# A change to a kernel

A Trainium2 kernel in raw Bass. Each change is traced through the code before it is run; then its result is given, and at the end why.

## The inputs

From the reference program:

~~~python
D_MODEL = 1024
BATCH = 1
SEQ = 256
DEPTH = 2
CHUNK = 64
Q_BLOCK = 128
SPARSE_Q_BLOCK = 64
D_MIX = D_MODEL
D_A = D_MIX // 2
D_B = D_MIX - D_A
HEAD_DIM = 64
A_HEADS = D_A // HEAD_DIM
B_HEADS = D_B // (2 * HEAD_DIM)
B_VDIM = 2 * HEAD_DIM
IDX_HEADS = 4
IDX_DIM = 64
TOPK_MAX = 256
ROPE_THETA = 500000.0
ROT_DIM = HEAD_DIM // 4
EPS = 1e-6
D_PLE = 256
NEG_INF = -1e30
D_IN = 3 * D_A + IDX_HEADS * IDX_DIM + IDX_DIM + IDX_HEADS + D_A + 4 * D_B
kernel_name = "hybrid_dsa_diffattn_sandwich_ple"
_drawn_inputs = setup_inputs
def setup_inputs(seed: int = 0) -> dict:
    key = jax.random.key(seed)
    ks = jax.random.split(key, 14)
    f32 = jnp.float32
    def nrm(k, shape, scale):
        return jax.random.normal(k, shape, f32) * scale
    return {
        "x": nrm(ks[0], (BATCH, SEQ, D_MODEL), 1.0),
        "p": nrm(ks[1], (DEPTH, BATCH, SEQ, D_PLE), 1.0),
        "pre_norm_g": 1.0 + nrm(ks[2], (DEPTH, D_MODEL), 0.02),
        "w_in": nrm(ks[3], (DEPTH, D_MODEL, D_IN), D_MODEL ** -0.5),
        "w_out": nrm(ks[4], (DEPTH, D_MIX, D_MODEL), D_MIX ** -0.5),
        "post_norm_g": 1.0 + nrm(ks[5], (DEPTH, D_MODEL), 0.02),
        "lambda_q1": nrm(ks[6], (DEPTH, HEAD_DIM), 0.1),
        "lambda_k1": nrm(ks[7], (DEPTH, HEAD_DIM), 0.1),
        "lambda_q2": nrm(ks[8], (DEPTH, HEAD_DIM), 0.1),
        "lambda_k2": nrm(ks[9], (DEPTH, HEAD_DIM), 0.1),
        "subln_g": 1.0 + nrm(ks[10], (DEPTH, B_VDIM), 0.02),
        "w_ple_gate": nrm(ks[11], (DEPTH, D_MODEL, D_MODEL), D_MODEL ** -0.5),
        "w_ple_proj": nrm(ks[12], (DEPTH, D_PLE, D_MODEL), D_PLE ** -0.5),
        "ple_norm_g": 1.0 + nrm(ks[13], (DEPTH, D_MODEL), 0.02),
    }
def setup_inputs(seed=0):
    import zlib
    import numpy as np
    out = dict(_drawn_inputs(seed))
    spreads = {}
    factors = {}
    for name, (base, spread) in spreads.items():
        noise = np.random.default_rng([zlib.crc32(name.encode()), seed]).standard_normal(out[name].shape)
        drawn = base * np.exp(spread * noise) if base else spread * noise
        out[name] = __import__('jax').numpy.asarray(drawn.astype(out[name].dtype))
    for name, factor in factors.items():
        out[name] = (out[name] * factor).astype(out[name].dtype)
    return out
~~~

## The kernel

This version passes the check below. Parts that the changes do not touch are left out, as marked.

~~~python
import math
from contextlib import ExitStack
import concourse.bass as bass
from concourse import mybir
DEPTH, SEQ, D_MODEL, D_PLE = 2, 256, 1024, 256
P = 128
NB = SEQ // P
KT = D_MODEL // P
HEAD = 64
CHUNK = 64
TOPK = min(256, SEQ // 4)
D_HALF = D_MODEL // 2
A_HEADS, B_HEADS, IDX_HEADS = 8, 4, 4
ROT = HEAD // 4
EPS = 1e-6
NEG = -1e30
INADMISSIBLE = -1e38
TAKEN = -3e38
IDX_W = IDX_HEADS * HEAD + HEAD + IDX_HEADS
N = 512
_sizes = [D_HALF, D_HALF, D_HALF, IDX_HEADS * HEAD, HEAD, IDX_HEADS, D_HALF, D_HALF, D_HALF, D_HALF, D_HALF]
_off = [sum(_sizes[:i]) for i in range(len(_sizes))]
COL = dict(QA=_off[0], KA=_off[1], VA=_off[2], IDX=_off[3], GA=_off[6], QB=_off[7], KB=_off[8], VB=_off[9],
           GB=_off[10])
KU = 2
IN_CHUNKS = ["IDX", "QB", "KB", "VB", "QA", "KA", "VA", "GA", "GB"]
UNITS = [("PLE", n, 0, KU, N) for n in range(2)]
for _c in IN_CHUNKS:
    UNITS += [(_c, 0, k, KU, IDX_W if _c == "IDX" else N) for k in range(0, KT, KU)]
for _c in ("WO", "WG"):
    UNITS += [(_c, n, k, KU, N) for n in range(2) for k in range(0, KT, KU)]
U = len(UNITS)
FIRST = {}
for _i, _u in enumerate(UNITS):
    FIRST.setdefault(_u[0], _i)
LAST_OF = {(_u[0], _u[1]): _i for _i, _u in enumerate(UNITS)}
UQ = KT // KU
B0_ORDER = [("PLE", 0), ("PLE", 1)] + [(c, 0) for c in IN_CHUNKS] + [("WO", 0), ("WO", 1), ("WG", 0), ("WG", 1)]
RAW_SLOTS, SLOTS = 5, 11
START = [1, 2, 5, 6, 7, 11, 12, 13, 15, 17, 19]
UE = KU * N
def layer_steps(L):
    out = []
    def mms(chunk, order, side):
        for i, (u, b) in enumerate(order):
            out.append(("mm", FIRST[chunk] + u, b))
            out.extend(side.get(i, ()))
    both = [(u, b) for u in range(UQ) for b in range(NB)]
    one = lambda b, n=UQ: [(u, b) for u in range(n)]
    ple = [(n, b) for n in range(2) for b in range(NB)]
    t8 = lambda src, b: [("t8", src, b, 0), ("t8", src, b, 1)]
    if L == 0:
        out += [("pT", 0), ("pre", 0, 0)]
        mms("PLE", ple, {0: [("pre", 1, 0)], 2: t8("h", 0), 3: t8("h", 1)})
        mms("IDX", both, {})
        mms("QB", both, {3: [("TI", 0)], 5: [("D", 0)], 6: [("D", 1)]})
    else:
        mms("PLE", ple, {0: [("ple0", 1, 1, L - 1)] + t8("h", 0), 2: [("ple1", 1, L - 1)]})
        mms("IDX", one(0), {0: [("pre", 1, L)]})
        mms("QB", one(0), {1: t8("h", 1)})
        mms("IDX", one(1), {})
        mms("QB", one(1), {1: [("TI", 0)], 2: [("D", 0)], 3: [("D", 1)]})
    mid = [[] for _ in range(6 * len(both))]
    placed = [(0, ("TI", 1)), (1, ("T", "QB", 0)), (2, ("D", 2)), (3, ("D", 3)), (4, ("T", "QB", 1)), (5, ("lam",)),
              (10, ("T", "KB", 0)), (12, ("T", "KB", 1)), (26, ("T", "QA", 0)), (28, ("T", "QA", 1)),
              (34, ("T", "KA", 0)), (36, ("T", "KA", 1))]
    placed += [(i, ("S", n)) for n, i in enumerate([11, 13, 15, 17, 19, 21, 35, 36, 37, 38, 40, 42])]
    placed += [(i, ("E", n)) for n, i in enumerate([11, 13, 15, 17, 19, 21, 35, 36, 37, 38, 40, 42])]
    placed += [(i, ("R", n)) for n, i in enumerate([12, 14, 16, 18, 20, 22, 37, 38, 39, 40, 42, 44])]
    placed += [(i, ("PT", n)) for n, i in enumerate([17, 21, 25, 37, 38, 40, 41, 42, 44])]
    placed += [(i, ("PV", n)) for n, i in enumerate([18, 23, 26, 40, 41, 42, 43, 44, 46])]
    placed += [(19, ("hv", 0)), (21, ("hn", 0)), (27, ("hv", 1)), (29, ("hn", 1))]
    placed += [(i, ("topk", 0, r)) for r, i in enumerate([1, 2, 3, 4, 5, 6, 7, 8])]
    placed += [(i, ("topk", 1, r)) for r, i in enumerate([9, 24, 25, 26, 27, 29, 31, 32])]
    rank = {"PV": 1, "PT": 2, "T": 3, "TI": 3, "D": 3, "S": 4, "E": 4.5, "hv": 5, "hn": 6, "R": 7, "topk": 8, "lam": 9}
    for i, step in sorted(placed, key=lambda q: (q[0], rank[q[1][0]], q[1][1:])):
        mid[i].append(step)
    for c, chunk in enumerate(["KB", "VB", "QA", "KA", "VA", "GA"]):
        mms(chunk, both, dict(enumerate(mid[c * len(both):(c + 1) * len(both)])))
    mms("GB", one(0), {})
    mms("GB", one(1), {2: t8("y", 0)})
    mms("WO", one(0, 2 * UQ), {4: t8("y", 1) + [("post0", 0, 0)]})
    mms("WO", one(1, 2 * UQ), {0: [("post0", 0, 1)], 1: [("post1", 0)], 4: [("post0", 1, 0)],
                               5: t8("x", 0) + ([("pT", L + 1)] if L + 1 < DEPTH else [])})
    mms("WG", one(0, 2 * UQ), {0: [("post0", 1, 1)], 1: [("post1", 1)], 4: [("ple0", 0, 0, L)], 5: t8("x", 1)})
    mms("WG", one(1, 2 * UQ), {0: [("ple0", 0, 1, L)], 1: [("ple1", 0, L)],
                               3: [("pre", 0, L + 1)] if L + 1 < DEPTH else [], 4: [("ple0", 1, 0, L)]})
    if L + 1 == DEPTH:
        out += [("ple0", 1, 1, L), ("ple1", 1, L)]
    return out
def all_steps():
    steps = [(L, s) for L in range(DEPTH) for s in layer_steps(L)]
    last_use = {}
    for pos, (L, s) in enumerate(steps):
        if s[0] == "mm":
            last_use[L * U + s[1]] = pos
    high, low = [[] for _ in steps], [[] for _ in steps]
    at = 0
    for g in range(DEPTH * U):
        at = max(at, START[g] if g < SLOTS else last_use[g - SLOTS] + 1)
        high[at].append(g)
        low[at + (g >= SLOTS)].append(g)
    return steps, high, low
def build(nc, x, p, pre_norm_g, w_in, w_out, post_norm_g, lambda_q1, lambda_k1, lambda_q2, lambda_k2, subln_g,
          w_ple_gate, w_ple_proj, ple_norm_g, rope, out):
    fp32, f32r, bf16 = mybir.dt.float32, mybir.dt.float32r, mybir.dt.bfloat16
    ALU, ACT, AX = mybir.AluOpType, mybir.ActivationFunctionType, mybir.AxisListType
    STEPS, HIGH, LOW = all_steps()
    ctx = ExitStack()
    with ctx:
        def sb(name, shape, dt=fp32):
            return ctx.enter_context(nc.sbuf_tensor(name, shape, dt))
        def sem(name):
            return ctx.enter_context(nc.semaphore(name))
        raw = sb("raw", [P, RAW_SLOTS, UE])
        w_hi = sb("w_hi", [P, SLOTS, UE], f32r)
        w_lo = sb("w_lo", [P, SLOTS, UE], f32r)
        resid = sb("resid", [P, NB, D_MODEL])
        work = sb("work", [P, NB, D_MODEL])
        act_hi = sb("act_hi", [P, NB, KT, P], f32r)
        act_lo = sb("act_lo", [P, NB, KT, P], f32r)
        p_raw = sb("p_raw", [P, NB, D_PLE])
        p_hi = sb("p_hi", [P, NB, D_PLE // P, P], f32r)
        p_lo = sb("p_lo", [P, NB, D_PLE // P, P], f32r)
        emb = sb("emb", [P, NB, D_MODEL])
        v_all = sb("v_all", [P, NB, 2, D_HALF])
        z_idx = v_all[:, :, 0, 0:6 * HEAD]
        gate = sb("gate", [P, NB, D_HALF])
        qT = [sb("qT_b", [P, 4, SEQ]), sb("qT_a", [P, 4, SEQ])]
        kT = sb("kT", [P, 4, SEQ])
        y_mix = [[qT[g][:, :, b * P:(b + 1) * P] for b in range(NB)] for g in range(2)]
        probs = sb("probs", [P, 4, N])
        pT = sb("pT", [P, 3, 4, P])
        idxT = pT[:, 0:2, :, :].rearrange("p a t q -> p (a t q)")[:, 0:3 * SEQ].rearrange("p (j t) -> p j t", j=3)
        score = [sb("score0", [P, P]), sb("score1", [P, SEQ])]
        sel_mask = [sb("sel_mask0", [P, P], bf16), sb("sel_mask1", [P, SEQ], bf16)]
        causal = sb("causal", [P, CHUNK], bf16)
        ident = sb("ident", [P, P])
        ident16 = sb("ident16", [P, P], bf16)
        g_norm = sb("g_norm", [P, D_MODEL])
        g_ple = sb("g_ple", [P, D_MODEL])
        g_sub = sb("g_sub", [P, P])
        lam_in = sb("lam_in", [P, 4, HEAD])
        lam_s = sb("lam_s", [P, 2])
        lam_e = sb("lam_e", [P, 2])
        neg_lam = sb("neg_lam", [P, 1])
        rot_tab = sb("rot_tab", [P, NB, 2 * ROT])
# ... lines 148 to 158 left out
        rstd = sb("rstd", [P, 3, NB])
# ... lines 160 to 163 left out
        minus_half = sb("minus_half", [P, B_HEADS])
        proj = [ctx.enter_context(nc.psum_tensor(f"proj{i}", [P, N], fp32)) for i in range(4)]
        sc = [ctx.enter_context(nc.psum_tensor(f"sc{i}", [P, N], fp32)) for i in range(2)]
        tr = ctx.enter_context(nc.psum_tensor("tr", [P, N], fp32))
        pv = ctx.enter_context(nc.psum_tensor("pv", [P, N], fp32))
# ... lines 169 to 171 left out
        b0_done = sem("b0_done")
# ... lines 173 to 175 left out
        rope_in, gpost_in, gple_in, small_in = (sem(n) for n in ("rope_in", "gpost_in", "gple_in", "small_in"))
        const_done = sem("const_done")
        sq_done = [sem(f"sq_done{i}") for i in range(3)]
        var_done = [sem(f"var_done{i}") for i in range(3)]
        rstd_done = [sem(f"rstd_done{i}") for i in range(3)]
        h_done, x1_done, x2_done = sem("h_done"), sem("x1_done"), sem("x2_done")
# ... lines 182 to 194 left out
        wo_scaled, wg_sig, e_done = sem("wo_scaled"), sem("wg_sig"), sem("e_done")
        lam_sum, lam_exp, lam_done = sem("lam_sum"), sem("lam_exp"), sem("lam_done")
        dve_chain, pool_chain = sem("dve_chain"), sem("pool_chain")
        stored = sem("stored")
        def bank_of(chunk, n, b):
            if chunk == "PLE":
                return 2 * (1 - n) + b
            if chunk in ("WO", "WG"):
                return (2 if b == 0 else 0) + n
            return 2 * (IN_CHUNKS.index(chunk) % 2) + b
        def wait_sum(eng, L, chunk, n, b):
            if b == 0:
                eng.wait_ge(b0_done, L * len(B0_ORDER) + B0_ORDER.index((chunk, n)) + 1)
            else:
                eng.wait_ge(unit_used, L * U + LAST_OF[chunk, n] + 1)
        Z_ORDER = ["QB", "KB", "QA", "KA"]
        def z_view(chunk, b):
            half = Z_ORDER.index(chunk) % 2
            return work[:, b, half * N:(half + 1) * N]
        tr_steps = [s for s in layer_steps(0) if s[0] in ("TI", "T", "PT")]
        TRN = len(tr_steps)
        def tr_index(L, s):
            return L * TRN + tr_steps.index(s) + 1
        def s_task(i):
            g, r = divmod(i, 6)
            if r < 2:
                return g, 0, list(range(r, 8, 2)), P
            q, odd = divmod(r - 2, 2)
            return g, 1, [4 * q + odd, 4 * q + odd + 2], SEQ
        def pt_task(n):
            si = [0, 2, 4, 6, 7, 8, 9, 10, 11][n]
            g, b, maps, keys = s_task(si)
            return g, b, [(m // 2 if g == 0 else m, kt, si, j * keys + kt * P)
                          for j, m in enumerate(maps) for kt in range(b + 1)]
        PT_OF_S = {}
# ... lines 230 to 232 left out
        PV_GROUP = [(0, 0, [0]), (0, 1, [1, 2]), (1, 0, [3, 4]), (1, 1, [5, 6, 7, 8])]
        T8_BASE = dict(h=0, y=4, x=8)
        def t8_index(kind, b, half):
            return T8_BASE[kind] + 2 * b + half
        block = ctx.enter_context(nc.Block())
        @block.sync
        def _(sp):
            sp.dma_start(p_raw[:, :, :], p[0, 0].rearrange("(b p) d -> p b d", p=P)).then_inc(p_in[0], 16)
            for g in range(DEPTH * U):
                L, u = divmod(g, U)
                chunk, n, k0, nk, cols = UNITS[u]
                if chunk == "PLE":
                    src = w_ple_proj[L, :, n * N:(n + 1) * N]
                elif chunk == "WO":
                    src = w_out[L, k0 * P:(k0 + nk) * P, n * N:(n + 1) * N]
                elif chunk == "WG":
                    src = w_ple_gate[L, k0 * P:(k0 + nk) * P, n * N:(n + 1) * N]
                else:
                    src = w_in[L, k0 * P:(k0 + nk) * P, COL[chunk]:COL[chunk] + cols]
                if g >= RAW_SLOTS:
                    sp.wait_ge(lo_done, g - RAW_SLOTS + 1)
                sp.dma_start(raw[:, g % RAW_SLOTS, 0:nk * cols].rearrange("p (k n) -> p k n", k=nk),
                             src.rearrange("(k p) n -> p k n", p=P)).then_inc(raw_in[g % RAW_SLOTS], 16)
            for i in range(2 * NB):
                b, n = divmod(i, 2)
                sp.wait_ge(x2_done, (DEPTH - 1) * 4 + i + 1)
                sp.dma_start(out[0, b * P:(b + 1) * P, n * N:(n + 1) * N], resid[:, b, n * N:(n + 1) * N])\
                    .then_inc(stored, 16)
            sp.wait_ge(stored, 16 * 2 * NB)
        @block.gpsimd
        def _(pool):
            chain = [0]
            def link(ins):
                chain[0] += 1
                ins.then_inc(pool_chain, 1)
                pool.wait_ge(pool_chain, chain[0])
            def bcast(vec):
                return vec.partition_broadcast(P)
            def load_p(L):
                pool.dma_start(p_raw[:, :, :], p[L, 0].rearrange("(b p) d -> p b d", p=P)).then_inc(p_in[L], 16)
            def load_small(L):
                for i, v in enumerate((lambda_q1, lambda_q2, lambda_k1, lambda_k2)):
                    pool.dma_start(lam_in[:, i, :], bcast(v[L, :])).then_inc(small_in, 16)
                pool.dma_start(g_sub[:, :], bcast(subln_g[L, :])).then_inc(small_in, 16)
            link(nc.gpsimd.memset(ident[:, :], 0.0))
            link(nc.gpsimd.affine_select(out=ident[:, :], in_=ident[:, :], compare_op=ALU.not_equal, fill=1.0, base=0,
                                         pattern=[[-1, P]], channel_multiplier=1))
            nc.gpsimd.tensor_copy(ident16[:, :], ident[:, :]).then_inc(const_done, 1)
            link(nc.gpsimd.memset(causal[:, :], 0.0))
            nc.gpsimd.memset(causal[0:CHUNK, :], NEG).then_inc(const_done, 1)
            link(nc.gpsimd.memset(minus_half[:, :], -0.5))
            rot_user = [None]
            def rope_rows(view, heads, b, done, value):
                if rot_user[0]:
                    pool.wait_ge(*rot_user[0])
                rot_user[0] = (done, value)
                lo_half, hi_half = view[:, :, 0:ROT // 2], view[:, :, ROT // 2:ROT]
                def table(t, cols):
                    return t[:, b:b + 1, cols].to_broadcast([P, heads, cols.stop - cols.start])
                nc.gpsimd.tensor_tensor(rot_a[:, 0:heads, :], view[:, :, 0:ROT], table(cos2, slice(0, ROT)), ALU.mult)
                nc.gpsimd.tensor_tensor(rot_b[:, 0:heads, 0:ROT // 2], hi_half, table(sin2, slice(0, ROT // 2)),
                                        ALU.mult)
                link(nc.gpsimd.tensor_tensor(rot_b[:, 0:heads, ROT // 2:ROT], lo_half,
                                             table(sin2, slice(ROT // 2, ROT)), ALU.mult))
                nc.gpsimd.tensor_tensor(view[:, :, 0:ROT], rot_a[:, 0:heads, :], rot_b[:, 0:heads, :],
                                        ALU.add).then_inc(done, 1)
            def inv_sqrt(i, L, b):
                pool.wait_ge(var_done[i], L * 2 + b + 1)
                nc.gpsimd.tensor_tensor(rstd[:, i, b:b + 1], var[:, i, b:b + 1], minus_half[:, 0:1],
                                        ALU.pow).then_inc(rstd_done[i], 1)
            for pos, (L, s) in enumerate(STEPS):
# ... lines 304 to 333 left out
                if kind == "t8" and s[1:] == ("h", 1, 1):
                    pool.wait_ge(h_done, L * 2 + 2)
                    pool.dma_start(g_norm[:, :], bcast(post_norm_g[L, :])).then_inc(gpost_in, 16)
                    if L == 0:
                        load_small(0)
                        pool.dma_start(g_ple[:, :], bcast(ple_norm_g[0, :])).then_inc(gple_in, 16)
                if kind == "post1" and s[1] == 1 and L + 1 < DEPTH:
                    pool.wait_ge(x1_done, L * 2 + 2)
                    pool.dma_start(g_norm[:, :], bcast(pre_norm_g[L + 1, :])).then_inc(gpre_in[L + 1], 16)
                    load_small(L + 1)
                if kind == "ple1" and s[1] == 1 and s[2] + 1 < DEPTH:
                    pool.wait_ge(x2_done, s[2] * 4 + 4)
                    pool.dma_start(g_ple[:, :], bcast(ple_norm_g[s[2] + 1, :])).then_inc(gple_in, 16)
        @block.scalar
        def _(act):
            def copy(dst, src, scale=1.0):
                return nc.scalar.activation(dst, src, ACT.Copy, scale=scale)
            def square_resid(L, b):
                nc.scalar.activation(work[:, b, :], resid[:, b, :], ACT.Square, scale=D_MODEL ** -0.5,
                                     accum_out=ssq[:, 0, b, 0:1]).then_inc(sq_done[0], 1)
            for b in range(NB):
                act.dma_start(resid[:, b, :], x[0, b * P:(b + 1) * P, :]).then_inc(x_in[b], 16)
                if b == 0:
                    act.dma_start(rot_tab[:, :, :], rope.rearrange("(b p) r -> p b r", p=P)).then_inc(rope_in, 16)
                    act.dma_start(g_norm[:, :], pre_norm_g[0, :].partition_broadcast(P)).then_inc(gpre_in[0], 16)
            for pos, (L, s) in enumerate(STEPS):
                for g in HIGH[pos]:
                    nk, cols = UNITS[g % U][3:]
                    act.wait_ge(raw_in[g % RAW_SLOTS], 16 * (g // RAW_SLOTS + 1))
                    if g >= SLOTS:
                        act.wait_ge(unit_used, g - SLOTS + 1)
                    copy(w_hi[:, g % SLOTS, 0:nk * cols], raw[:, g % RAW_SLOTS, 0:nk * cols]).then_inc(hi_done, 1)
                kind = s[0]
                if kind == "mm":
                    chunk, n, k0, nk, cols = UNITS[s[1]]
                    b = s[2]
                    if s[1] != LAST_OF[chunk, n] or chunk in ("WO", "WG"):
                        continue
                    ps = proj[bank_of(chunk, n, b)]
                    wait_sum(act, L, chunk, n, b)
                    if chunk == "PLE":
                        if L > 0:
                            act.wait_ge(e_done, (L - 1) * 4 + 2 * b + n + 1)
                        copy(emb[:, b, n * N:(n + 1) * N], ps[:, :]).then_inc(ple_out, 1)
                    elif chunk == "IDX":
                        nqk = 5 * HEAD
                        copy(z_idx[:, b, 0:nqk], ps[:, 0:nqk])
                        copy(z_idx[:, b, nqk:nqk + HEAD], ps[:, 4 * HEAD:nqk])
                        copy(w_idx[:, b, :], ps[:, nqk:nqk + IDX_HEADS], IDX_HEADS ** -0.5).then_inc(idx_out, 1)
                    elif chunk in Z_ORDER:
                        copy(z_view(chunk, b), ps[:, :]).then_inc(z_out, 1)
                    elif chunk in ("VB", "VA"):
                        copy(v_all[:, b, int(chunk == "VA"), :], ps[:, :]).then_inc(v_out, 1)
                    else:
                        if chunk == "GB":
                            act.wait_ge(y_done, L * 4 + b + 1)
                        else:
                            if L > 0:
                                act.wait_ge(y_done, (L - 1) * 4 + 2 + b + 1)
                        nc.scalar.activation(gate[:, b, :], ps[:, :], ACT.Sigmoid).then_inc(sig_done, 1)
                elif kind == "pT":
                    m = s[1]
                    act.wait_ge(ptr_done, m + 1)
                    copy(p_hi[:, :, :, :].rearrange("p b k t -> p (b k t)"), pv[:, :]).then_inc(p_hi_done, 1)
                elif kind == "pre":
                    b, M = s[1:]
                    if M == 0:
                        act.wait_ge(x_in[b], 16)
                    else:
                        act.wait_ge(x2_done, (M - 1) * 4 + 2 * b + 2)
                    square_resid(M, b)
                elif kind == "t8":
                    i = t8_index(s[1], s[2], s[3])
                    act.wait_ge(t8_done, L * 12 + i + 1)
                    copy(act_hi[:, s[2], 4 * s[3]:4 * s[3] + 4, :].rearrange("p k t -> p (k t)"),
                         sc[s[3]][:, :]).then_inc(at_hi, 1)
                elif kind == "TI":
                    b = s[1]
                    act.wait_ge(tr_done, tr_index(L, s))
                    copy(idxT[:, :, b * P:(b + 1) * P], tr[:, 0:3 * P].rearrange("p (j t) -> p j t", j=3))\
                        .then_inc(tr_out, 1)
                elif kind == "T":
                    chunk, b = s[1:]
                    act.wait_ge(tr_done, tr_index(L, s))
                    dst = qT[int(chunk[1] == "A")] if chunk[0] == "Q" else kT
                    copy(dst[:, :, b * P:(b + 1) * P], tr[:, :].rearrange("p (j t) -> p j t", j=4),
                         HEAD ** -0.5 if chunk[0] == "Q" else 1.0).then_inc(tr_out, 1)
                elif kind == "D":
                    i = s[1]
                    act.wait_ge(dots_done, L * 4 + i + 1)
                    w = 2 * P * (i // 2 + 1)
                    nc.scalar.activation(probs[:, i, 0:w], sc[i % 2][:, 0:w], ACT.Relu, scale=HEAD ** -0.5)\
                        .then_inc(relu_done, 1)
                elif kind == "E":
                    i = s[1]
                    g, b, maps, keys = s_task(i)
                    act.wait_ge(max_done, L * 12 + i + 1)
                    if i < 4:
                        act.wait_ge(score_done, L * 2 + i // 2 + 1)
                    elif i - 4 in PT_OF_S:
                        act.wait_ge(tr_done, tr_index(L, ("PT", PT_OF_S[i - 4])))
                    else:
                        act.wait_ge(mix_done, L * 3 + (i - 4) // 2 + 1)
                    for j, m in enumerate(maps):
                        last = nc.scalar.activation(probs[:, i % 4, j * keys:(j + 1) * keys],
# ... lines 439 to 442 left out
                elif kind == "PT":
                    n = s[1]
                    act.wait_ge(tr_done, tr_index(L, s))
                    if n >= 3:
                        act.wait_ge(pv_done, L * 9 + n - 2)
                    copy(pT[:, n % 3, :, :].rearrange("p t q -> p (t q)"), tr[:, :]).then_inc(tr_out, 1)
                elif kind == "PV":
                    for g, b, members in PV_GROUP:
                        if g == 0 and s[1] == members[-1]:
                            act.wait_ge(pv_done, L * 9 + members[-1] + 1)
                            act.wait_ge(mix_done, L * 3 + (1 if b == 0 else 3))
                            for h in range(B_HEADS):
                                last = nc.scalar.activation(y_mix[0][b][:, h, :], pv[:, h * P:(h + 1) * P],
                                                            ACT.Square, scale=row_rec[:, 0, b, 2 * h:2 * h + 1],
                                                            accum_out=ssq_h[:, b, h:h + 1])
                            last.then_inc(sqh_done, 1)
                elif kind == "post0":
                    b, n = s[1:]
                    wait_sum(act, L, "WO", n, b)
                    nc.scalar.activation(work[:, b, n * N:(n + 1) * N], proj[bank_of("WO", n, b)][:, :], ACT.Square,
                                         scale=D_MODEL ** -0.5, accum_out=ssq[:, 1, b, n:n + 1]).then_inc(sq_done[1], 1)
                elif kind == "ple0":
                    b, n, M = s[1:]
                    wait_sum(act, M, "WG", n, b)
                    half = work[:, b, n * N:(n + 1) * N]
                    nc.scalar.activation(half, proj[bank_of("WG", n, b)][:, :], ACT.Sigmoid).then_inc(wg_sig, 1)
                    act.wait_ge(e_done, M * 4 + 2 * b + n + 1)
                    if 2 * b + n:
                        act.wait_ge(sq_done[2], M * 4 + 2 * b + n)
                    nc.scalar.activation(gate[:, 1, :], half, ACT.Square, scale=D_MODEL ** -0.5,
                                         accum_out=ssq[:, 2, b, n:n + 1]).then_inc(sq_done[2], 1)
                elif kind == "lam":
                    act.wait_ge(lam_sum, L + 1)
                    nc.scalar.activation(lam_e[:, :], lam_s[:, :], ACT.Exp).then_inc(lam_exp, 1)
        @block.vector
        def _(dve):
            chain = [0]
            def link(ins):
                chain[0] += 1
                ins.then_inc(dve_chain, 1)
                dve.wait_ge(dve_chain, chain[0])
            def lambda_of(L):
                lam_init = 0.8 - 0.6 * math.exp(-0.3 * L)
                dve.wait_ge(small_in, 16 * 5 * (L + 1))
                link(nc.vector.tensor_tensor(lam_in[:, 0:2, :], lam_in[:, 0:2, :], lam_in[:, 2:4, :], ALU.mult))
                nc.vector.tensor_reduce(lam_s[:, :], lam_in[:, 0:2, :], AX.X, ALU.add).then_inc(lam_sum, 1)
                nc.vector.tensor_scalar(g_sub[:, :], g_sub[:, :], 1.0 - lam_init, None, ALU.mult)
                dve.wait_ge(lam_exp, L + 1)
                nc.vector.tensor_scalar(neg_lam[:, :], lam_e[:, 1:2], lam_e[:, 0:1], -lam_init, ALU.subtract, ALU.add)\
                    .then_inc(lam_done, 1)
            def add_eps(i, L, b, parts):
                dve.wait_ge(sq_done[i], parts * (L * 2 + b + 1))
                if parts == 2:
                    nc.vector.tensor_scalar(var[:, i, b:b + 1], ssq[:, i, b, 0:1], ssq[:, i, b, 1:2], EPS, ALU.add,
                                            ALU.add).then_inc(var_done[i], 1)
                else:
                    nc.vector.tensor_scalar(var[:, i, b:b + 1], ssq[:, i, b, 0:1], EPS, None, ALU.add)\
                        .then_inc(var_done[i], 1)
            for pos, (L, s) in enumerate(STEPS):
                for g in LOW[pos]:
                    nk, cols = UNITS[g % U][3:]
                    dve.wait_ge(hi_done, g + 1)
                    nc.vector.tensor_tensor(w_lo[:, g % SLOTS, 0:nk * cols], raw[:, g % RAW_SLOTS, 0:nk * cols],
                                            w_hi[:, g % SLOTS, 0:nk * cols].bitcast(fp32), ALU.subtract)\
                        .then_inc(lo_done, 1)
                kind = s[0]
                if kind == "mm":
# ... lines 510 to 514 left out
                    i = L * 4 + (0 if g else 2) + b + 1
                    dve.wait_ge(sig_done, i)
                    nc.vector.tensor_tensor(gate[:, b, :], proj[bank_of(chunk, n, b)][:, :], gate[:, b, :], ALU.mult)\
                        .then_inc(glu_done, 1)
                    dve.wait_ge(glu_done, i)
                    dve.wait_ge(pv_out, L * 4 + 2 * g + b + 1)
                    nc.vector.tensor_tensor(y_mix[g][b], y_mix[g][b],
                                            gate[:, b, :].rearrange("p (j t) -> p j t", j=4), ALU.mult)\
                        .then_inc(y_done, 1)
                elif kind == "pT":
                    m = s[1]
                    dve.wait_ge(p_hi_done, m + 1)
                    nc.vector.tensor_tensor(p_lo[:, :, :, :].rearrange("p b k t -> p (b k t)"), pv[:, :],
                                            p_hi[:, :, :, :].rearrange("p b k t -> p (b k t)").bitcast(fp32),
                                            ALU.subtract).then_inc(p_lo_done, 1)
                elif kind == "pre":
                    b, M = s[1:]
                    add_eps(0, M, b, 1)
                    dve.wait_ge(rstd_done[0], M * 2 + b + 1)
                    dve.wait_ge(gpre_in[M], 16)
                    nc.vector.scalar_tensor_tensor(work[:, b, :], resid[:, b, :], rstd[:, 0, b:b + 1], g_norm[:, :],
                                                   ALU.mult, ALU.mult).then_inc(h_done, 1)
                elif kind == "t8":
                    i = t8_index(s[1], s[2], s[3])
                    dve.wait_ge(at_hi, L * 12 + i + 1)
                    nc.vector.tensor_tensor(act_lo[:, s[2], 4 * s[3]:4 * s[3] + 4, :].rearrange("p k t -> p (k t)"),
                                            sc[s[3]][:, :],
                                            act_hi[:, s[2], 4 * s[3]:4 * s[3] + 4, :].rearrange("p k t -> p (k t)")
                                            .bitcast(fp32), ALU.subtract).then_inc(at_lo, 1)
                elif kind == "D":
# ... lines 545 to 547 left out
                    keys = (b + 1) * P
                    dve.wait_ge(relu_done, L * 4 + s[1] + 1)
                    for h in range(IDX_HEADS):
                        r = probs[:, 2 * b + h % 2, (h // 2) * keys:(h // 2 + 1) * keys]
# ... lines 552 to 560 left out
                elif kind == "topk":
                    b, r = s[1:]
                    keys = (b + 1) * P
                    if r == 0:
                        dve.wait_ge(score_done, L * 2 + b + 1)
                        link(nc.vector.memset(score[b][0:CHUNK, keys - CHUNK:keys], INADMISSIBLE))
                    link(nc.vector.max(top8[:, :], score[b][:, :]))
# ... lines 568 to 571 left out
                elif kind == "S":
                    i = s[1]
                    g, b, maps, keys = s_task(i)
                    dve.wait_ge(s_done, L * 12 + i + 1)
                    if L * 12 + i >= 2:
                        dve.wait_ge(exp_done, L * 12 + i - 1)
                    nc.vector.tensor_reduce(neg_max[:, i % 2, 0:len(maps)],
                                            sc[i % 2][:, :].rearrange("p (m k) -> p m k", k=keys), AX.X, ALU.max,
                                            negate=True).then_inc(max_done, 1)
                elif kind == "R":
                    i = s[1]
                    g, b, maps, keys = s_task(i)
                    dve.wait_ge(exp_done, L * 12 + i + 1)
                    own = slice(maps[0], maps[-1] + 1, 2)
                    rec = nc.vector.reciprocal(row_rec[:, g, b, own], row_sum[:, g, b, own])
                    if g == 0 and i % 2:
                        link(rec)
                        if L * 3 + i // 2:
                            dve.wait_ge(mix_done, L * 3 + i // 2)
                        for j, m in enumerate(maps):
                            ins = nc.vector.scalar_tensor_tensor(mix_c[:, j:j + 1], row_rec[:, 0, b, m:m + 1],
# ... lines 593 to 602 left out
                elif kind == "PV":
                    for gi, (g, b, members) in enumerate(PV_GROUP):
                        if s[1] != members[-1]:
                            continue
                        if g == 1:
                            dve.wait_ge(pv_done, L * 9 + members[-1] + 1)
                            dve.wait_ge(rec_done, L * 6 + (2 if b == 0 else 6))
                            nc.vector.tensor_tensor(
                                y_mix[1][b].rearrange("p j (h d) -> p j h d", d=HEAD),
# ... lines 612 to 615 left out
                elif kind == "hv":
                    b = s[1]
                    dve.wait_ge(sqh_done, L * 2 + b + 1)
                    nc.vector.tensor_scalar(var_h[:, b, :], ssq_h[:, b, :], 1.0 / P, EPS, ALU.mult, ALU.add)\
                        .then_inc(varh_done, 1)
                elif kind == "hn":
                    b = s[1]
                    dve.wait_ge(rstdh_done, L * 2 + b + 1)
                    link(nc.vector.tensor_tensor(scale_h[:, b, :], rstd_h[:, b, :],
                                                 row_rec[:, 0, b, :].rearrange("p (h c) -> p h c", c=2)[:, :, 0],
                                                 ALU.mult))
                    for h in range(B_HEADS):
                        ins = nc.vector.scalar_tensor_tensor(
                            y_mix[0][b][:, h, :], pv[:, h * P:(h + 1) * P],
                            scale_h[:, b, h:h + 1], g_sub[:, :], ALU.mult, ALU.mult)
                    ins.then_inc(pv_out, 1)
                elif kind == "lam":
                    lambda_of(L)
                elif kind == "post1":
                    b = s[1]
                    add_eps(1, L, b, 2)
                    dve.wait_ge(rstd_done[1], L * 2 + b + 1)
                    dve.wait_ge(gpost_in, 16 * (L + 1))
                    for n in range(2):
                        nc.vector.scalar_tensor_tensor(work[:, b, n * N:(n + 1) * N],
                                                       proj[bank_of("WO", n, b)][:, :], rstd[:, 1, b:b + 1],
                                                       g_norm[:, n * N:(n + 1) * N], ALU.mult, ALU.mult)\
                            .then_inc(wo_scaled, 1)
                    dve.wait_ge(wo_scaled, L * 4 + 2 * b + 2)
                    nc.vector.tensor_tensor(resid[:, b, :], resid[:, b, :], work[:, b, :], ALU.add)\
                        .then_inc(x1_done, 1)
                elif kind == "ple0":
                    b, n, M = s[1:]
                    half = work[:, b, n * N:(n + 1) * N]
                    dve.wait_ge(wg_sig, M * 4 + 2 * b + n + 1)
                    nc.vector.tensor_tensor(half, half, emb[:, b, n * N:(n + 1) * N], ALU.mult).then_inc(e_done, 1)
                elif kind == "ple1":
                    b, M = s[1:]
                    add_eps(2, M, b, 2)
                    dve.wait_ge(rstd_done[2], M * 2 + b + 1)
                    dve.wait_ge(gple_in, 16 * (M + 1))
                    for n in range(2):
                        cols = slice(n * N, (n + 1) * N)
                        link(nc.vector.scalar_tensor_tensor(work[:, b, cols], work[:, b, cols], rstd[:, 2, b:b + 1],
                                                            g_ple[:, cols], ALU.mult, ALU.mult))
                        nc.vector.tensor_tensor(resid[:, b, cols], resid[:, b, cols], work[:, b, cols], ALU.add)\
                            .then_inc(x2_done, 1)
        @block.tensor
        def _(pe):
            def wait_bank(L, chunk, n, b):
                prev = L - 1
                if chunk == "PLE":
                    if L > 0:
                        pe.wait_ge(wg_sig, prev * 4 + (1 if n == 0 else 3) + b)
                elif chunk == "IDX":
                    pe.wait_ge(ple_out, L * 4 + 2 + b + 1)
                elif chunk == "QB":
                    pe.wait_ge(ple_out, L * 4 + b + 1)
                elif chunk == "KB":
                    pe.wait_ge(idx_out, L * 2 + b + 1)
                elif chunk == "VB":
                    pe.wait_ge(z_out, L * 8 + b + 1)
                elif chunk == "QA":
                    pe.wait_ge(z_out, L * 8 + 2 + b + 1)
                elif chunk == "KA":
                    pe.wait_ge(v_out, L * 4 + b + 1)
                elif chunk == "VA":
                    pe.wait_ge(z_out, L * 8 + 4 + b + 1)
                elif chunk == "GA":
                    pe.wait_ge(z_out, L * 8 + 6 + b + 1)
                elif chunk == "GB":
                    pe.wait_ge(v_out, L * 4 + 2 + b + 1)
                elif chunk == "WO":
                    pe.wait_ge(glu_done, L * 4 + 2 * b + n + 1)
                else:
                    pe.wait_ge(wo_scaled, L * 4 + 2 * b + n + 1)
            def wait_tr(L, s):
                i = tr_index(L, s)
                if i > 1:
                    pe.wait_ge(tr_out, i - 1)
            pe.wait_ge(const_done, 2)
            for pos, (L, s) in enumerate(STEPS):
                kind = s[0]
                if kind == "mm":
                    u, b = s[1:]
                    g = L * U + u
                    chunk, n, k0, nk, cols = UNITS[u]
                    ps = proj[bank_of(chunk, n, b)][:, 0:cols]
                    if k0 == 0:
                        wait_bank(L, chunk, n, b)
                    pe.wait_ge(lo_done, g + 1)
                    if chunk == "PLE":
                        pe.wait_ge(p_lo_done, L + 1)
                        src_hi, src_lo = p_hi, p_lo
# ... lines 710 to 735 left out
                elif kind == "t8":
# ... lines 737 to 742 left out
                    else:
                        pe.wait_ge(x1_done, L * 2 + b + 1)
                    if i in (4, 5):
                        pe.wait_ge(exp_done, L * 12 + 7 + i)
# ... lines 747 to 838 left out
_INS = ["x", "p", "pre_norm_g", "w_in", "w_out", "post_norm_g", "lambda_q1", "lambda_k1", "lambda_q2", "lambda_k2",
        "subln_g", "w_ple_gate", "w_ple_proj", "ple_norm_g"]
def kernel(**inputs):
# ... lines 842 to 847 left out
    for name in _INS:
        a = _np.ascontiguousarray(inputs[name])
        arrays[f"in_{name}_dram"] = a
        args.append(nc.dram_tensor(f"in_{name}_dram", a.shape, _mybir.dt.from_np(a.dtype), kind="ExternalInput").ap())
# ... lines 852 to 856 left out
    args.append(nc.dram_tensor("rope_dram", table.shape, _mybir.dt.float32, kind="ExternalInput").ap())
    args.append(nc.dram_tensor("out_0_dram", (1, SEQ, D_MODEL), _mybir.dt.float32, kind="ExternalOutput").ap())
# ... lines 859 to 862 left out
~~~

## The check

Each version is built for the chip and then run in the instruction-level simulator with its race detector on. The run must end, and the outputs must be finite and agree with the reference within bounds. A version can fail by a data race, a semaphore race, a deadlock, NaN or inf, wrong values, a read of memory that it has not written, or a refusal by the build. The simulator fills memory that was never written with NaN and refuses most reads of bytes that still belong to an earlier tile. The race detector takes semaphore waits and drains, with what follows from them, as order. Queue order serves between TensorE's matmuls and transposes, except in the row-tile case below; on another engine it does not order a compute instruction's write after an earlier compute instruction's read, whatever the distance. It also counts as data races, when nothing orders them, two engines on one PSUM bank and 32-partition quadrant, reads included; two matmuls from different row tiles of one tiling mode into one bank and quadrant; and two Pool instructions in which different Q7 cores both read or both write the same 16 partitions, the cores being counted from each operand's start partition. A wait on an engine's compute instruction covers its earlier compute instructions. Most reads of SBUF or PSUM bytes last written under another tensor's name are refused, padding included.

## Change 1, to the kernel above

~~~diff
--- before.py
+++ after.py
@@ -35,9 +35,11 @@
     FIRST.setdefault(_u[0], _i)
 LAST_OF = {(_u[0], _u[1]): _i for _i, _u in enumerate(UNITS)}
 UQ = KT // KU
+HOLD = 5
+WARM = 8
 B0_ORDER = [("PLE", 0), ("PLE", 1)] + [(c, 0) for c in IN_CHUNKS] + [("WO", 0), ("WO", 1), ("WG", 0), ("WG", 1)]
 RAW_SLOTS, SLOTS = 5, 11
-START = [1, 2, 5, 6, 7, 11, 12, 13, 15, 17, 19]
+START = [1, 2, 5, 6, 7, 11, 12, 13, 15, 17, 19] + [20 + 4 * i // 3 for i in range(12)]
 UE = KU * N
 def layer_steps(L):
     out = []
@@ -55,8 +57,9 @@
         mms("IDX", both, {})
         mms("QB", both, {3: [("TI", 0)], 5: [("D", 0)], 6: [("D", 1)]})
     else:
-        mms("PLE", ple, {0: [("ple0", 1, 1, L - 1)] + t8("h", 0), 2: [("ple1", 1, L - 1)]})
-        mms("IDX", one(0), {0: [("pre", 1, L)]})
+        out += [("ple0", 1, 1, L - 1)] + t8("h", 0)
+        mms("PLE", ple, {0: [("ple1", 1, L - 1)], 2: [("pre", 1, L)]})
+        mms("IDX", one(0), {})
         mms("QB", one(0), {1: t8("h", 1)})
         mms("IDX", one(1), {})
         mms("QB", one(1), {1: [("TI", 0)], 2: [("D", 0)], 3: [("D", 1)]})
@@ -96,8 +99,17 @@
             last_use[L * U + s[1]] = pos
     high, low = [[] for _ in steps], [[] for _ in steps]
     at = 0
+    hold = set()
+    for pos, (L, s) in enumerate(steps):
+        if s[0] == "ple0" and L and s[1:3] == (1, 1):
+            hold |= set(range(pos, pos + HOLD))
     for g in range(DEPTH * U):
-        at = max(at, START[g] if g < SLOTS else last_use[g - SLOTS] + 1)
+        at = START[g] if g < len(START) else at + 1
+        if g >= SLOTS:
+            at = max(at, last_use[g - SLOTS] + 1)
+        if g >= len(START):
+            while steps[at][1][0] != "mm" or at in hold:
+                at += 1
         high[at].append(g)
         low[at + (g >= SLOTS)].append(g)
     return steps, high, low
@@ -129,6 +141,7 @@
         qT = [sb("qT_b", [P, 4, SEQ]), sb("qT_a", [P, 4, SEQ])]
         kT = sb("kT", [P, 4, SEQ])
         y_mix = [[qT[g][:, :, b * P:(b + 1) * P] for b in range(NB)] for g in range(2)]
+        e_g = [qT[b][:, :, :].rearrange("p j t -> p (j t)") for b in range(NB)]
         probs = sb("probs", [P, 4, N])
         pT = sb("pT", [P, 3, 4, P])
         idxT = pT[:, 0:2, :, :].rearrange("p a t q -> p (a t q)")[:, 0:3 * SEQ].rearrange("p (j t) -> p j t", j=3)
@@ -274,13 +287,13 @@
                 for i, v in enumerate((lambda_q1, lambda_q2, lambda_k1, lambda_k2)):
                     pool.dma_start(lam_in[:, i, :], bcast(v[L, :])).then_inc(small_in, 16)
                 pool.dma_start(g_sub[:, :], bcast(subln_g[L, :])).then_inc(small_in, 16)
+            nc.gpsimd.memset(minus_half[:, :], -0.5)
             link(nc.gpsimd.memset(ident[:, :], 0.0))
             link(nc.gpsimd.affine_select(out=ident[:, :], in_=ident[:, :], compare_op=ALU.not_equal, fill=1.0, base=0,
                                          pattern=[[-1, P]], channel_multiplier=1))
             nc.gpsimd.tensor_copy(ident16[:, :], ident[:, :]).then_inc(const_done, 1)
             link(nc.gpsimd.memset(causal[:, :], 0.0))
             nc.gpsimd.memset(causal[0:CHUNK, :], NEG).then_inc(const_done, 1)
-            link(nc.gpsimd.memset(minus_half[:, :], -0.5))
             rot_user = [None]
             def rope_rows(view, heads, b, done, value):
                 if rot_user[0]:
@@ -351,6 +364,8 @@
             def square_resid(L, b):
                 nc.scalar.activation(work[:, b, :], resid[:, b, :], ACT.Square, scale=D_MODEL ** -0.5,
                                      accum_out=ssq[:, 0, b, 0:1]).then_inc(sq_done[0], 1)
+            act.wait_ge(const_done, 2)
+            copy(lam_e[:, :], minus_half[:, 0:2])
             for b in range(NB):
                 act.dma_start(resid[:, b, :], x[0, b * P:(b + 1) * P, :]).then_inc(x_in[b], 16)
                 if b == 0:
@@ -459,7 +474,9 @@
                 elif kind == "post0":
                     b, n = s[1:]
                     wait_sum(act, L, "WO", n, b)
-                    nc.scalar.activation(work[:, b, n * N:(n + 1) * N], proj[bank_of("WO", n, b)][:, :], ACT.Square,
+                    if b == 1:
+                        act.wait_ge(sq_done[1], L * 4 + n + 1)
+                    nc.scalar.activation(gate[:, n, :], proj[bank_of("WO", n, b)][:, :], ACT.Square,
                                          scale=D_MODEL ** -0.5, accum_out=ssq[:, 1, b, n:n + 1]).then_inc(sq_done[1], 1)
                 elif kind == "ple0":
                     b, n, M = s[1:]
@@ -631,35 +648,38 @@
                     ins.then_inc(pv_out, 1)
                 elif kind == "lam":
                     lambda_of(L)
+                elif kind == "post0":
+                    b, n = s[1:]
+                    if n == 0:
+                        dve.wait_ge(sq_done[1], L * 4 + 2 * b + 1)
+                    else:
+                        add_eps(1, L, b, 2)
+                    dve.wait_ge(gpost_in, 16 * (L + 1))
+                    nc.vector.tensor_tensor(work[:, b, n * N:(n + 1) * N], proj[bank_of("WO", n, b)][:, :],
+                                            g_norm[:, n * N:(n + 1) * N], ALU.mult).then_inc(wo_scaled, 1)
                 elif kind == "post1":
                     b = s[1]
-                    add_eps(1, L, b, 2)
                     dve.wait_ge(rstd_done[1], L * 2 + b + 1)
-                    dve.wait_ge(gpost_in, 16 * (L + 1))
-                    for n in range(2):
-                        nc.vector.scalar_tensor_tensor(work[:, b, n * N:(n + 1) * N],
-                                                       proj[bank_of("WO", n, b)][:, :], rstd[:, 1, b:b + 1],
-                                                       g_norm[:, n * N:(n + 1) * N], ALU.mult, ALU.mult)\
-                            .then_inc(wo_scaled, 1)
                     dve.wait_ge(wo_scaled, L * 4 + 2 * b + 2)
-                    nc.vector.tensor_tensor(resid[:, b, :], resid[:, b, :], work[:, b, :], ALU.add)\
-                        .then_inc(x1_done, 1)
+                    nc.vector.scalar_tensor_tensor(resid[:, b, :], work[:, b, :], rstd[:, 1, b:b + 1], resid[:, b, :],
+                                                   ALU.mult, ALU.add).then_inc(x1_done, 1)
                 elif kind == "ple0":
                     b, n, M = s[1:]
                     half = work[:, b, n * N:(n + 1) * N]
                     dve.wait_ge(wg_sig, M * 4 + 2 * b + n + 1)
                     nc.vector.tensor_tensor(half, half, emb[:, b, n * N:(n + 1) * N], ALU.mult).then_inc(e_done, 1)
+                    dve.wait_ge(e_done, M * 4 + 2 * b + n + 1)
+                    dve.wait_ge(gple_in, 16 * (M + 1))
+                    link(nc.vector.tensor_tensor(e_g[b][:, n * N:(n + 1) * N], half, g_ple[:, n * N:(n + 1) * N],
+                                                 ALU.mult))
                 elif kind == "ple1":
                     b, M = s[1:]
                     add_eps(2, M, b, 2)
                     dve.wait_ge(rstd_done[2], M * 2 + b + 1)
-                    dve.wait_ge(gple_in, 16 * (M + 1))
                     for n in range(2):
                         cols = slice(n * N, (n + 1) * N)
-                        link(nc.vector.scalar_tensor_tensor(work[:, b, cols], work[:, b, cols], rstd[:, 2, b:b + 1],
-                                                            g_ple[:, cols], ALU.mult, ALU.mult))
-                        nc.vector.tensor_tensor(resid[:, b, cols], resid[:, b, cols], work[:, b, cols], ALU.add)\
-                            .then_inc(x2_done, 1)
+                        nc.vector.scalar_tensor_tensor(resid[:, b, cols], e_g[b][:, cols], rstd[:, 2, b:b + 1],
+                                                       resid[:, b, cols], ALU.mult, ALU.add).then_inc(x2_done, 1)
         @block.tensor
         def _(pe):
             def wait_bank(L, chunk, n, b):
@@ -694,6 +714,8 @@
                 if i > 1:
                     pe.wait_ge(tr_out, i - 1)
             pe.wait_ge(const_done, 2)
+            for i in range(WARM):
+                nc.tensor.matmul(sc[0][:, 0:P], ident[:, :], ident[:, :], start=True, stop=True)
             for pos, (L, s) in enumerate(STEPS):
                 kind = s[0]
                 if kind == "mm":
~~~

### Trace

1. Hunks in order.
- `HOLD`, `WARM` constants; `START` grows from 11 to 23 entries.
- For L>0: `ple0(1,1,L-1)` and `t8("h",0)` move ahead of the PLE matmuls; `ple1(1,L-1)` moves after PLE mm 0 and `pre(1,L)` after mm 2.
- `all_steps`: new positions for the `w_hi`/`w_lo` splits (`hi_done`, `lo_done`, `unit_used`).
- `e_g[b]`: a view of `qT[b]`, 1024 fp32 per partition.
- Pool: the `minus_half` memset moves first and loses its `link`.
- ACT: waits `const_done` 2, copies `minus_half[:, 0:2]` into `lam_e`.
- ACT `post0`: the Square output goes to `gate[:, n, :]`; new `sq_done[1]` wait for b=1.
- DVE: new `post0` (`add_eps`, `proj`×`g_norm` into `work`, `wo_scaled`); `post1` fused; `ple0` writes `e_g`; `ple1` reads it.
- PE: 8 warm-up matmuls into `sc[0][:, 0:P]`.

2. Split schedule. U = 2+36+16 = 54 and SLOTS = 11. In layer 0, positions 0 and 1 are pT and pre, and the PLE mms sit at 2, 4, 5, 8. IDX takes 11–18, and QB starts at 19 with unit 6.
- g=11: START 20, last use of g=0 is 4, so the high split is at 20 and the low at 21.
- g=17: START 28, last use of g=6 is 20.
- g=22: START 34. Unit 11's first use is 34 and its last is 37, so `at` = 38.
- Does a split land after its first use? Unit 11 is split at 20/21 and used from 34. Unit 22 (KA) is far later than 38.
- From g=23, `at` advances one mm position per unit. Units consumed by `both` take two positions each, so `last_use[g-11]+1` binds.
- In the `one` stretches, WO's 8 units are freed by GA and GB uses. WG unit 46 follows last use of 35 (GB, b=1), and WG unit 53 follows last use of 42 (WO b=1, mm 4). It is delayed to about one per mm and first used at WG(0) mm 7, about ten mms later.
- At the layer boundary, g=54,55 follow 43,44 in WO(1). g=57–64 follow WG units 46–53 in WG(1), and g=64 waits for WG(1) mm 7+1, which is `ple0(1,1)`, the start of the hold.
- Hold covers ple0, t8, t8, PLE mm 0, ple1, so g=64 goes to PLE mm 1. It is a KB unit, used after IDX and QB. The IDX units 56–59 are split inside WO(1)/WG(1).
- No cycle appears from the splits.

3. Pool start and ACT copy. The `minus_half` memset precedes the linked `ident` memset and both `const_done` increments. A wait on an engine's compute instruction covers its earlier compute instructions, so ACT's `wait_ge(const_done, 2)` and Pool's first `link` both order it before its readers. `minus_half` is [P,4], so 0:2 is in range. The later Exp into `lam_e` follows waits on ACT's later increments (`hi_done` to DVE, then `lam_sum`), and that covers the write-after-write.

4. Warm-up. PE has waited `const_done` 2, so `ident` is written. The matmul is fp32 into PSUM with `start=True`. The next user of `sc[0]` is PE's t8 transpose, in TensorE queue order. ACT reads only after `t8_done`. This closes.

5. ACT `post0` writing `gate[:, n, :]`. DVE last reads `gate[:, b, :]` in the `y_mix` multiply that increments `y_done`: GB b=0 is count 3 and GB b=1 is count 4 in layer 0.
- `post0(0,0)` writes `gate[:,0]` after `wait_sum(WO,0,0)`. Those matmuls consume `t8("y",0)`, which must follow y_done 3. It also comes after ACT's `t8("y",1)` copies in the same side list, which wait `t8_done`.
- `post0(0,1)` writes `gate[:,1]`, read up to y_done 4. ACT has waited `t8_done` for `t8("y",1)`, whose PE transposes read `y_mix[0][1]` and so depend on y_done 4. PE's wait for kind "y" is in left-out lines.
- b=1, n=0 waits `sq_done[1]` ≥ 1 and n=1 waits ≥ 2, which are the earlier writes of the same halves. In layer 1 the values are 5 and 6.
- `ple0`'s Square into `gate[:,1]` first comes at `ple0(0,0)`, which has no `sq_done[2]` wait. It waits `e_done`, from DVE's `ple0(0,0)`. DVE earlier ran `post0(1,1)` with `add_eps` waiting `sq_done[1]` ≥ 4. The overwrite is ordered.

6. DVE `post0` against ACT on the same bank. For n=0 it waits `sq_done[1]` ≥ 1 (b=0) or 3 (b=1). For n=1, `add_eps` waits 2 or 4. Each is ACT's read of that very bank, so the two never overlap there. `wo_scaled` counts 1..4 in order (0,0), (0,1), (1,0), (1,1), matching PE's `L*4+2*b+n+1` for WG. `work[:, b]` held QA/KA, whose last readers are the "T" transposes; ACT's waits on `tr_done` precede `sq_done[1]`. `var_done[1]` now fires at `post0(b,1)`. Pool's `inv_sqrt` call is in left-out lines; it waits `var_done`, and DVE needs `rstd_done[1]` only at `post1`, the next side step. Pool's `g_norm` reload waits `x1_done` 2, which covers the `post0` reads. The value (proj·g)·rstd + resid is unchanged.

7. `e_g` over `qT`. `e_g[0]` is all of `qT_b` and `e_g[1]` all of `qT_a`, read and written under the same tensor names.
- The first write is at `ple0(0,0)`, after `wg_sig`, which follows WG matmuls, later on PE than both `t8("y")`. PE's reads of `y_mix` are covered.
- Both halves are written before `ple1(b)` reads them, each with `link`.
- Is `e_g[1]` of layer 0 overwritten early? `ple1(1,0)` reads `qT_a` early in layer 1; QA's "T" copy comes much later. QB's "T" into `qT_b` is in `mid`, after `ple1(0,0)`. ACT waits `x2_done` 2 and 4 in `pre`, which covers both reads.
- ACT's Square and DVE's new multiply both only read `half` in SBUF.
- The next write to `work[:, b]` is `square_resid`, after `x2_done`, which follows `add_eps(2)` waiting `sq_done[2]`.
- Pool's `g_ple` reload waits `x2_done` 4, later on DVE than every `g_ple` read. `gple_in` 32 is first needed at layer 1's `ple0(0,0)`, well after that reload.

8. Reordered layer-1 start. PLE mm 0 (n=0, b=0, bank 2) waits `wg_sig` ≥ 1; mm 1 (bank 3) waits 2; mm 2 (bank 0) waits 3; mm 3 (bank 1) waits 4. WG banks are 2, 3, 0, 1, which matches. `ple0(1,1)` now precedes all of them. ACT's `pre(1,1)` waits `x2_done` 4, from `ple1(1,0)` placed two mms earlier. The `emb` copies wait `e_done` 1 and 3 for n=0, then 2 and 4, all issued earlier. `t8("h",0)` keeps its place after `ple0(1,1)` and needs `h_done` 3 from `pre(0,1)` in WG(1). It overwrites `act_hi[:,0]`, last read by WG(0). The order of t8 steps is unchanged, so the counts hold.

9. Weighing. No count mismatch, cycle or unordered access was found in the printed lines. The riskiest new access is ACT's Square into `gate[:,1]` at `post0(0,1)`. It is closed by ACT's `wait_ge(t8_done, ...)` for `t8("y",1)`, with PE's own wait there left out. A race or a stall from the unseen Pool and PE lines remains possible but is not shown. The version is expected to pass.

Verdict before the run: it passes the check (chance of passing: 80 in 100).

### Result

The version passed the check.

## Why change 1 passed

A near version failed with a data race:

~~~text
PsumBankConflict: PSUM bank conflict (core 0): DVE READ(proj2) and the earlier Activation READ(proj2) both use PSUM bank 2, partitions 0-31, and nothing orders them: the earlier instruction is Activation instruction #156 and engine DVE is only synchronized with Activation instructions through #155.
Prior Instruction I-821 : ACT Activation wait:S[b0_done]>=12 out=[dt.float32@gate_set:[[1024, 128], [1, 512]], dt.float32@ssq_set+4:[[12, 128], [1, 1]]] in=[dt.float32@proj2_set:[[512, 128], [1, 512]], 0, 0.03125, 0] func=ActivationFunctionType.Square  update:S[sq_done1]++1
[cut]
~~~

From that version to this one:

~~~diff
--- before.py
+++ after.py
@@ -651,5 +651,8 @@
                 elif kind == "post0":
                     b, n = s[1:]
-                    wait_sum(dve, L, "WO", n, b)
+                    if n == 0:
+                        dve.wait_ge(sq_done[1], L * 4 + 2 * b + 1)
+                    else:
+                        add_eps(1, L, b, 2)
                     dve.wait_ge(gpost_in, 16 * (L + 1))
                     nc.vector.tensor_tensor(work[:, b, n * N:(n + 1) * N], proj[bank_of("WO", n, b)][:, :],
@@ -657,6 +660,6 @@
                 elif kind == "post1":
                     b = s[1]
-                    add_eps(1, L, b, 2)
                     dve.wait_ge(rstd_done[1], L * 2 + b + 1)
+                    dve.wait_ge(wo_scaled, L * 4 + 2 * b + 2)
                     nc.vector.scalar_tensor_tensor(resid[:, b, :], work[:, b, :], rstd[:, 1, b:b + 1], resid[:, b, :],
                                                    ALU.mult, ALU.add).then_inc(x1_done, 1)
@@ -707,5 +710,4 @@
                 else:
                     pe.wait_ge(wo_scaled, L * 4 + 2 * b + n + 1)
-                    pe.wait_ge(sq_done[1], L * 4 + 2 * b + n + 1)
             def wait_tr(L, s):
                 i = tr_index(L, s)
~~~

The new DVE `post0` reads the same WO accumulator bank that ACT squares in its own `post0`. In the near version both engines waited on `wait_sum`, the matmul's completion, and DVE also on the DMA semaphore `gpost_in`, so nothing ordered them against each other.

The message shows this pair. The Square waits `b0_done` ≥ 12, and ("WO", 0) is index 11 of `B0_ORDER`, plus 1. `bank_of("WO", 0, 0)` is 2, the named `proj2`.

The rule is that two engines may not use one PSUM bank and quadrant at once, even when both only read. It comes from the message. The Trainium skill, "PSUM — Partial Sum Buffer", agrees: on trn2 a ScalarE read beside a VectorE read raises a collision error and mostly returns wrong data.

This version makes DVE wait on the Square itself. For n=0, `dve.wait_ge(sq_done[1], L * 4 + 2 * b + 1)` gives 1 and 3 in layer 0. For n=1, `add_eps(1, L, b, 2)`, moved from `post1`, waits for 2 and 4. Each count is the Square of that same bank, counts 1 to 4 being banks 2, 3, 0, 1. In the kernel before the change, `add_eps` at the head of `post1` gave this protection, because both `proj` reads came after it.

The trace in hindsight. Step 6 decided it: the `sq_done[1]` counts 1, 3, 2 and 4 match each bank's Square.

Step 2 has three errors, none affecting the outcome:
- "first use is 34 and its last is 37, so `at` = 38": the true values are 35, 38 and 39. The next bullet's "used from 34" repeats the error; unit 11 is first used at 35.
- "freed by GA and GB uses": units 38–45 follow 27–34, which are VA, GA and GB.
- "56–59 are split inside WO(1)/WG(1)": unit 56 lands at WG(0) mm 0.

Step 9 ranked the `gate` write as riskiest, but the near run failed on the bank read. Steps 5 and 6 rested on left-out lines, namely PE's "y" wait and Pool's `inv_sqrt` call. The pass settles both doubts for the simulator.

To carry over. When a change moves a PSUM read earlier, so that a second engine reads an accumulator another engine also reads, a shared wait on the matmul is not enough. Check that waits or drains order one reader after the other's own read of that bank, as a wait on its completion count does.
